# A change to a kernel

A Trainium2 kernel in raw Bass for eight cores. Each change is traced through the code before it is run; then its result is given, and at the end why.

## The inputs

From the reference program:

~~~python
D_MODEL = 1024
BATCH = 16
SEQ = 4096
DEPTH = 1
GRID_W = 64
CTX_LEN = 256
POOL_WIDTH = 512
POOL_WINDOWS = (2, 4, 8, 16)
POOL_GROUPS = len(POOL_WINDOWS)
POOL_GC = POOL_WIDTH // POOL_GROUPS
N_HEADS = 16
N_KV_HEADS = 4
GROUP = N_HEADS // N_KV_HEADS
HEAD_DIM = 64
ATTN_WIDTH = N_HEADS * HEAD_DIM
KV_WIDTH = N_KV_HEADS * HEAD_DIM
WINDOW = 128
Q_BLOCK = 128
ROPE_BASE = 10000.0
ROPE_AXIS_DIM = HEAD_DIM // 2
EPS = 1e-6
NEG_INF = -1e30
SPLITS = (POOL_WIDTH, POOL_WIDTH, ATTN_WIDTH, KV_WIDTH, KV_WIDTH, ATTN_WIDTH, 2 * D_MODEL)
IN_WIDTH = POOL_WIDTH * 2 + ATTN_WIDTH * 2 + KV_WIDTH * 2 + 2 * D_MODEL
K_OFF = 2 * POOL_WIDTH + ATTN_WIDTH
V_OFF = K_OFF + KV_WIDTH
kernel_name = "hybrid_pool_window_gqa_dit_block"
def setup_inputs(seed: int = 0) -> dict:
    key = jax.random.key(seed)
    ks = jax.random.split(key, 16)
    f32 = jnp.float32
    nrm = lambda k, shp, s: jax.random.normal(k, shp, f32) * s
    return {
        "x": nrm(ks[0], (BATCH, SEQ, D_MODEL), 1.0),
        "c": nrm(ks[1], (BATCH, D_MODEL), 1.0),
        "ctx": nrm(ks[2], (BATCH, CTX_LEN, D_MODEL), 1.0),
        "c_ctx": nrm(ks[3], (D_MODEL,), 1.0),
        "w_mod": nrm(ks[4], (DEPTH, D_MODEL, 3 * D_MODEL), 0.5 * D_MODEL ** -0.5),
        "b_mod": nrm(ks[5], (DEPTH, 3 * D_MODEL), 0.02),
        "norm_pre_g": 1.0 + nrm(ks[6], (DEPTH, D_MODEL), 0.05),
        "norm_post_g": 1.0 + nrm(ks[7], (DEPTH, D_MODEL), 0.05),
        "w_in": nrm(ks[8], (DEPTH, D_MODEL, IN_WIDTH), D_MODEL ** -0.5),
        "pool_w": nrm(ks[9], (DEPTH, POOL_GROUPS, POOL_GC, POOL_GC), POOL_GC ** -0.5),
        "pool_scale": 0.5 + nrm(ks[10], (DEPTH, POOL_WIDTH), 0.1),
        "sink": nrm(ks[11], (DEPTH, N_HEADS), 0.5),
        "w_branch_a": nrm(ks[12], (DEPTH, POOL_WIDTH, D_MODEL), POOL_WIDTH ** -0.5),
        "w_branch_b": nrm(ks[13], (DEPTH, ATTN_WIDTH, D_MODEL), ATTN_WIDTH ** -0.5),
        "w_out": nrm(ks[14], (DEPTH, D_MODEL, D_MODEL), D_MODEL ** -0.5),
    }
~~~

## The kernel

This version passes the check below. Parts that the changes do not touch are left out, as marked.

~~~python
import numpy as np
from contextlib import ExitStack
import concourse.bass as bass
import concourse.mybir as mybir
from concourse.ap import AP
from concourse.bass_utils import run_bass_kernel_spmd
F32 = mybir.dt.float32
BF16 = mybir.dt.bfloat16
AF = mybir.ActivationFunctionType
ALU = mybir.AluOpType
D = 1024
NCORES = 8
BPC = 2
# ... lines 14 to 26 left out
class Tracker:
# ... lines 28 to 33 left out
    def _need(self, eng, ev, waits):
# ... lines 35 to 44 left out
    def _apply_waits(self, eng, waits):
# ... lines 46 to 54 left out
    def emit(self, eng, fn, reads=(), writes=(), inc=True, dma_sem=None):
# ... lines 56 to 61 left out
        for b in reads:
            self._need(eng, b.last_w, waits)
            if b.excl:
                for r in b.readers:
                    if r[0] != eng:
                        self._need(eng, r, waits)
        for b in writes:
            self._need(eng, b.last_w, waits)
            for r in b.readers:
                self._need(eng, r, waits)
        self._apply_waits(eng, waits)
        if dma_sem is not None:
# ... lines 74 to 89 left out
        self.ops[eng].append((sorted(waits.items()), fn, incspec))
        return ev
    def barrier(self):
        allv = dict(self.count)
        for eng in ENGINES:
            waits = {}
            for key, val in allv.items():
                if val > 0 and self.known[eng].get(key, 0) < val:
                    if eng == "pe" and key == "pe":
                        continue
                    waits[key] = val
            self._apply_waits(eng, waits)
            if waits:
                self.ops[eng].append((sorted(waits.items()), None, None))
    def final_wait(self, eng, keys):
        waits = {k: self.count[k] for k in keys if self.count.get(k, 0) > 0}
        self._apply_waits(eng, waits)
        self.ops[eng].append((sorted(waits.items()), None, None))
    def replay_engine(self, eng, eobj, sems):
        for waits, fn, incspec in self.ops[eng]:
# ... lines 110 to 145 left out
    return np.concatenate([mid.reshape(128, 512), edge.reshape(128, 128)], axis=1).astype(np.float32)
def build_program(L, STOP=0):
    NT = L // 128
    nc = bass.Bass("TRN2", target_bir_lowering=False)
    def din(name, shape):
        return nc.dram_tensor(name, list(shape), F32, kind="ExternalInput").ap()
# ... lines 152 to 168 stand in the diff
    band_d = din("band", [128, 640])
    y_d = nc.dram_tensor("y", [BPC, L, D], F32, kind="ExternalOutput").ap()
    ggs_d = nc.dram_tensor("gg_scr", [BPC, D], F32, kind="ExternalOutput").ap()
    tr = Tracker()
    E = tr.emit
    es = ExitStack()
    semkeys = list(ENGINES)
    def pstep(t):
        return t[:].ap[0][0]
    def view(t, off, dims):
        a = t[:]
        return AP(a.tensor, a.offset + off, [[a.ap[0][0], 128]] + [list(d) for d in dims])
    def pview(t, p0, pn, off, dims):
        a = t[p0:p0 + pn]
        return AP(a.tensor, a.offset + off, [[a.ap[0][0], pn]] + [list(d) for d in dims])
# ... lines 184 to 195 stand in the diff
        sh = sb("sh", [128, 32], F32)
        gg = sb("gg", [128, D], F32)
        esink = sb("esink", [128, 16], F32)
# ... lines 199 to 208 left out
        def next_bank():
            j = min((q for q in range(NPB) if q not in busy), key=lambda q: pbuf[q].touch)
            claim([j])
            return pball[:, j * 512:(j + 1) * 512], pbuf[j]
# ... lines 213 to 216 left out
        def hold_pair():
            j, bufs = next_pair()
# ... lines 219 to 222 left out
        def pbv(j, off, dims):
            return view(pball, j * 512 + off, dims)
        B = {}
        def bf(name):
            if name not in B:
                B[name] = Buf(name)
            return B[name]
        dma_sems = []
        def dsem(name):
            if name not in dma_sems:
                dma_sems.append(name)
            return name
        E("pool", lambda e: e.memset(mh[:], -0.5), writes=[bf("mh")])
# ... lines 236 to 361 stand in the diff
        yb = sb("yb", [128, D], BF16)
        krot = sb("krot", [128, 256], BF16)
        rt1 = sb("rt1", [128, 512], F32)
        rt2 = sb("rt2", [128, 512], F32)
        qT = sb("qT", [128, 8, 128], BF16)
# ... lines 367 to 384 stand in the diff
        c_eps1 = float(D * EPS)
        c_eps2 = float(D * 16.0 * EPS)
        work = []
        for b in range(BPC):
            for t in range(2):
                work.append(("ctx", b, t))
# ... lines 391 to 407 stand in the diff
            xt = xs_[k % NX]
            xb = bf(f"xt{k % NX}")
            E("act", lambda e: e.activation(out=xsb[:], in_=xt[:], func=AF.Square, accum_out=small[:, 0:1]),
              reads=[xb], writes=[bf("xsb"), bf("ss")])
            E("dve", lambda e: e.tensor_scalar_add(out=small[:, 1:2], in0=small[:, 0:1], scalar1=c_eps1), reads=[bf("ss")], writes=[bf("ssb")])
            E("pool", lambda e: e.tensor_tensor(out=small[:, 2:3], in0=small[:, 1:2], in1=mh[:], op=ALU.pow),
              reads=[bf("ssb"), bf("mh")], writes=[bf("rstd")])
        def norm_scale(k):
            if k >= NW:
                return
            xt = xs_[k % NX]
            E("act", lambda e: e.activation(out=xsb[:], in_=xt[:], func=AF.Copy, scale=small[:, 2:3]),
              reads=[bf(f"xt{k % NX}"), bf("rstd")], writes=[bf("xsb")])
        def turn(name, out, src, reads, writes):
            E("sp", lambda e: e.dma_start_transpose(out=out, in_=src), reads=reads, writes=writes, dma_sem=dsem("t_" + name))
        def norm_T(k):
            if k >= NW:
                return
            h3 = k % 3
            turn(f"x{h3}", hT[h3][:], xsb[:], [bf("xsb")], [bf(f"hT{h3}_{c}") for c in range(8)])
        def modulate(k):
            if k >= NW:
                return
            h3 = k % 3
            j = 2 if work[k][0] == "ctx" else work[k][1]
            for c in range(8):
# ... lines 434 to 459 stand in the diff
        def v_copy(pb, pbb, dst, dbuf):
            E("act", lambda e: e.activation(out=dst, in_=AP(pb.tensor, pb.offset + 256, [pb.ap[0], [64, 4], [1, 64]]), func=AF.Copy),
# ... lines 462 to 469 stand in the diff
            turn(f"k{ring}", kT[ring][:], krot[:], [bf("krot")], [bf(f"kT{ring}")])
        def do_xa(k):
            ring = k % NR
# ... lines 473 to 485 stand in the diff
        pt_next = [0]
        late_out = []
        def attend(k):
            _, b, i = work[k]
            ring, rprev, rnext = k % NR, (k - 1) % NR, (k + 1) % NR
            slot = k % NX
            h3 = k % 3
# ... lines 493 to 501 left out
            def qk(*which):
                todo = [(p, name) for p, name in which if name in blocks]
                got = []
                for p, name in todo:
                    kt, kb, koff, kpitch, _, _, _, _ = blocks[name]
# ... lines 507 to 525 left out
            def pv(p):
                j, bufs = hold_pair()
                names = list(held[p])
                for par in range(2):
                    for r in range(4):
                        for ti, name in enumerate(names):
                            _, _, _, _, vt, vb, voff, _ = blocks[name]
# ... lines 533 to 544 left out
                E("pool", lambda e: e.tensor_tensor(out=view(Gbr, 0, [[256, 2], [64, 4], [1, 64]]), in0=view(Gb, p * 512, [[64, 2], [128, 4], [1, 64]]),
                                                    in1=view(small, d0 + 8, [[4, 2], [1, 4], [0, 64]]), op=ALU.mult),
                  reads=[bf(f"Gb{p}"), bf(f"rec{p}")], writes=[bf("Gbr")])
                def fin():
                    release(j)
                    E("dve", lambda e: e.tensor_tensor(out=view(yb, p * 512, [[64, 2], [128, 4], [1, 64]]), in0=pbv(j, 0, [[512, 2], [128, 4], [1, 64]]),
# ... lines 551 to 579 stand in the diff
                for g in range(4):
                    def mm(rs, c0, c1, boff, start, stop, g=g):
                        E("pe", lambda e: e.matmul(out=pb[:, g * 128 + c0:g * 128 + c1], lhsT=xa[rs][:, g * 128:(g + 1) * 128],
                                                   rhs=band[:, boff:boff + c1 - c0], start=start, stop=stop),
# ... lines 584 to 592 left out
                        mm(ring, 0, 128, mid, True, False)
                    if i > 0:
# ... lines 595 to 607 stand in the diff
                pa, pab = next_bank()
                for c4 in range(4):
                    cd = rd * 4 + c4
                    for c in range(4):
# ... lines 612 to 631 stand in the diff
                j, bufs = hold_pair()
# ... lines 633 to 641 stand in the diff
                E("pool", lambda e: e.tensor_tensor(out=small[:, 6:7], in0=small[:, 5:6], in1=mh[:], op=ALU.pow),
                  reads=[bf("ss2s"), bf("mh")], writes=[bf("r2")])
                def fin():
                    release(j)
                    for nb in range(2):
# ... lines 647 to 650 left out
                        E("pool", lambda e, nb=nb, sc_=sc_: e.tensor_tensor(out=xs_[slot][:, nb * 512:(nb + 1) * 512], in0=xs_[slot][:, nb * 512:(nb + 1) * 512],
                                                                           in1=sc_[:], op=ALU.add),
                          reads=[scb, bf(f"xt{slot}")], writes=[bf(f"xt{slot}")])
                    E("sp", lambda e: e.dma_start(out=y_d[b, i * 128:(i + 1) * 128, :], in_=xs_[slot][:]), reads=[bf(f"xt{slot}")],
                      writes=[bf(f"xt{slot}")], dma_sem=dsem(f"d_y{slot}"))
# ... lines 656 to 740 stand in the diff
            attend(k)
        tr.final_wait("sp", [k for k in dma_sems if k.startswith("d_y")])
        print("sbuf remaining", nc.sbuf_bytes_remaining, {e: len(tr.ops[e]) for e in ENGINES})
        sems = {}
        for k in list(ENGINES) + dma_sems:
            sems[k] = es.enter_context(nc.semaphore(k))
        with nc.Block() as block:
            @block.sync
            def _(e):
                tr.replay_engine("sp", e, sems)
            @block.scalar
            def _(e):
                tr.replay_engine("act", e, sems)
            @block.vector
            def _(e):
                tr.replay_engine("dve", e, sems)
            @block.gpsimd
            def _(e):
                tr.replay_engine("pool", e, sems)
            @block.tensor
            def _(e):
                tr.replay_engine("pe", e, sems)
    return nc
def _prep_shared(w_mod, b_mod, norm_pre_g, norm_post_g, w_in, pool_w, pool_scale, sink, w_branch_a, w_branch_b, w_out, L):
# ... lines 765 to 767 left out
    colperm = (hp[:, None] * 64 + np.arange(64)[None, :]).reshape(-1)
    xa_c = w_in[:, 0:512]
    ga_c = w_in[:, 512:1024]
    q_c = w_in[:, 1024:2048][:, colperm]
    k_c = w_in[:, 2048:2304]
# ... lines 773 to 793 stand in the diff
        "band": band_tables(),
    }
    return shared
_PROGRAMS = {}
def kernel_impl(x, c, ctx, c_ctx, w_mod, b_mod, norm_pre_g, norm_post_g, w_in, pool_w, pool_scale,
# ... lines 799 to 803 left out
    Bn, L, _ = x.shape
# ... lines 805 to 813 left out
        cT = np.ascontiguousarray(c3.reshape(4, 8, 128).transpose(2, 1, 0).reshape(128, 32))
# ... lines 815 to 827 left out
~~~

## The check

Each version is built for the chip and then run in the instruction-level simulator with its race detector on. The run must end, and the outputs must be finite and agree with the reference within bounds. A version can fail by a data race, a semaphore race, a deadlock, NaN or inf, wrong values, a read of memory that it has not written, or a refusal by the build. The simulator fills memory that was never written with NaN and refuses most reads of bytes that still belong to an earlier tile.

## Change 1, to the kernel above

~~~diff
--- before.py
+++ after.py
@@ -152,17 +152,10 @@
     x_d = din("x", [BPC, L, D])
     ctx_d = din("ctx", [BPC, CTX, D])
     cT_d = din("cT", [128, 32])
-    wtok_d = din("w_tok", [D, 3072])
-    wfeat_d = din("w_feat", [D, 2560])
-    wa_d = din("w_a", [512, D])
-    wb_d = din("w_b", [D, D])
-    wout_d = din("w_o", [D, D])
+    wall_d = din("w_all", [16, 128, 4096])
     poolw_d = din("pool_w", [128, 512])
-    wmod_d = din("w_mod", [D, 3072])
-    bmodT_d = din("b_modT", [128, 16])
-    bgate_d = din("b_gate", [1, D])
-    gpreT_d = din("g_preT", [128, 8])
-    gpost_d = din("g_post", [1, D])
+    wmod_d = din("w_mod", [6, 128, 4096])
+    cst_d = din("cst", [128, 44])
     pscale_d = din("pool_scale", [1, 512])
     sink_d = din("sink", [1, 16])
     rope_d = din("rope", [NT, 128, 128])
@@ -184,12 +177,10 @@
     with es:
         def sb(name, shape, dt, stack=es):
             return stack.enter_context(nc.sbuf_tensor("s_" + name, list(shape), dt))
-        Wtok = sb("Wtok", [128, 8, 3072], BF16)
-        Wfeat = sb("Wfeat", [128, 8, 2560], BF16)
+        W = sb("W", [128, 11, 8, 512], BF16)
         Wa = sb("Wa", [128, 4, D], BF16)
-        Wb = sb("Wb", [128, 8, D], BF16)
-        Wo = sb("Wo", [128, 8, D], BF16)
-        Wp = sb("Wp", [128, 4, 128], BF16)
+        Wb = sb("Wb", [128, 2, 8, 512], BF16)
+        Wo = sb("Wo", [128, 2, 8, 512], BF16)
         band = sb("band", [128, 640], BF16)
         mh = sb("mh", [128, 1], F32)
         gs = sb("gs", [128, 32], F32)
@@ -236,126 +227,11 @@
         def ld(dst_ap, src_ap, bname):
             s_ = dsem("d_" + bname)
             E("sp", lambda e: e.dma_start(out=dst_ap, in_=src_ap), writes=[bf(bname)], dma_sem=s_)
-        with ExitStack() as ps_:
-            NS = 5
-            stg = [sb(f"stg{i}", [128, 1536], F32, ps_) for i in range(NS)]
-            pscl = sb("pscl", [128, 512], F32, ps_)
-            sinkb = sb("sinkb", [128, 16], F32, ps_)
-            ld(pscl[:], pscale_d.partition_broadcast(128), "pscl")
-            ld(sinkb[:], sink_d.partition_broadcast(128), "sinkb")
-            cast_rr = {"i": 0, "s": 0}
-            def load_cast(dst_ap, src_ap, n, dst_buf, mul_ap=None):
-                si = cast_rr["s"] % NS
-                cast_rr["s"] += 1
-                sbuf_ = bf(f"stg{si}")
-                s_ = dsem(f"d_stg{si}")
-                E("sp", lambda e: e.dma_start(out=stg[si][:, 0:n], in_=src_ap), writes=[sbuf_], dma_sem=s_)
-                if mul_ap is not None:
-                    E("dve", lambda e: e.tensor_tensor(out=dst_ap, in0=stg[si][:, 0:n], in1=mul_ap, op=ALU.mult),
-                      reads=[sbuf_, bf("pscl")], writes=[dst_buf])
-                    return
-                ci = cast_rr["i"] % 2
-                cast_rr["i"] += 1
-                if ci == 0:
-                    E("dve", lambda e: e.tensor_copy(out=dst_ap, in_=stg[si][:, 0:n]), reads=[sbuf_], writes=[dst_buf])
-                else:
-                    E("act", lambda e: e.activation(out=dst_ap, in_=stg[si][:, 0:n], func=AF.Copy), reads=[sbuf_], writes=[dst_buf])
-            for k in range(8):
-                for h in range(2):
-                    load_cast(Wtok[:, k, h * 1536:(h + 1) * 1536], wtok_d[k * 128:(k + 1) * 128, h * 1536:(h + 1) * 1536], 1536, bf("Wtok"))
-            for k in range(8):
-                for h in range(2):
-                    load_cast(Wfeat[:, k, h * 1280:(h + 1) * 1280], wfeat_d[k * 128:(k + 1) * 128, h * 1280:(h + 1) * 1280], 1280, bf("Wfeat"))
-            for k in range(4):
-                load_cast(Wa[:, k, :], wa_d[k * 128:(k + 1) * 128, :], 1024, bf("Wa"))
-            for k in range(8):
-                load_cast(Wb[:, k, :], wb_d[k * 128:(k + 1) * 128, :], 1024, bf("Wb"))
-            for k in range(8):
-                load_cast(Wo[:, k, :], wout_d[k * 128:(k + 1) * 128, :], 1024, bf("Wo"))
-            load_cast(view(Wp, 0, [[1, 512]]), poolw_d, 512, bf("Wp"), mul_ap=pscl[:])
-            load_cast(band[:], band_d, 640, bf("band"))
-            E("act", lambda e: e.activation(out=esink[:], in_=sinkb[:], func=AF.Exp), reads=[bf("sinkb")], writes=[bf("esink")])
-            tr.barrier()
-        with ExitStack() as ps_:
-            wst = [sb(f"wst{i}", [128, 8, 512], F32, ps_) for i in range(2)]
-            cT = sb("cT", [128, 32], F32, ps_)
-            th = sb("th", [128, 32], F32, ps_)
-            sc = sb("sc", [128, 32], F32, ps_)
-            screp = [sb(f"screp{j}", [128, 8, 128], F32, ps_) for j in range(BPC)]
-            mT = sb("mT", [128, 64], F32, ps_)
-            bmodT = sb("bmodT", [128, 16], F32, ps_)
-            gpreT = sb("gpreT", [128, 8], F32, ps_)
-            bgate = sb("bgate", [128, D], F32, ps_)
-            gpost = sb("gpost", [128, D], F32, ps_)
-            gtmp = sb("gtmp", [128, 512], F32, ps_)
-            ggt1 = sb("ggt", [128, D], F32, ps_)
-            ggt = [ggt1, ggt1]
-            ld(cT[:], cT_d, "cT")
-            def load_wmod(blk):
-                wi = blk % 2
-                E("sp", lambda e: e.dma_start(
-                    out=wst[wi][:], in_=wmod_d[:, blk * 512:(blk + 1) * 512].rearrange("(k p) n -> p k n", p=128)),
-                  writes=[bf(f"wst{wi}")], dma_sem=dsem(f"d_wst{wi}"))
-            load_wmod(0)
-            load_wmod(1)
-            ld(bmodT[:], bmodT_d, "bmodT")
-            ld(gpreT[:], gpreT_d, "gpreT")
-            ld(bgate[:], bgate_d.partition_broadcast(128), "bgate")
-            ld(gpost[:], gpost_d.partition_broadcast(128), "gpost")
-            E("act", lambda e: e.activation(out=th[:], in_=cT[:], func=AF.Tanh, scale=0.5), reads=[bf("cT")], writes=[bf("th")])
-            E("dve", lambda e: e.scalar_tensor_tensor(out=sc[:], in0=th[:], scalar=1.0, in1=cT[:], op0=ALU.add, op1=ALU.mult),
-              reads=[bf("th"), bf("cT")], writes=[bf("sc")])
-            E("dve", lambda e: e.tensor_scalar_mul(out=sc[:], in0=sc[:], scalar1=0.5), reads=[bf("sc")], writes=[bf("sc")])
-            for j in range(BPC):
-                E("dve", lambda e, j=j: e.tensor_copy(out=screp[j][:], in_=view(sc, j, [[4, 8], [0, 128]])),
-                  reads=[bf("sc")], writes=[bf(f"screp{j}")])
-            psA, psAb = next_bank()
-            psG = [[next_bank() for nb in range(2)] for j in range(BPC)]
-            for blk in range(6):
-                wi = blk % 2
-                if blk < 4:
-                    for cc in range(4):
-                        ch = blk * 4 + cc
-                        for k in range(8):
-                            E("pe", lambda e, wi=wi, cc=cc, ch=ch, k=k: e.matmul(
-                                out=psA[:, ch * 4:(ch + 1) * 4], lhsT=wst[wi][:, k, cc * 128:(cc + 1) * 128],
-                                rhs=sc[:, k * 4:(k + 1) * 4], start=(k == 0), stop=(k == 7)),
-                              reads=[bf(f"wst{wi}"), bf("sc")], writes=[psAb], inc=(k == 7))
-                else:
-                    nb = blk - 4
-                    for j in range(BPC):
-                        pg, pgb = psG[j][nb]
-                        for k in range(8):
-                            E("pe", lambda e, wi=wi, j=j, k=k, pg=pg: e.matmul(
-                                out=pg[:, :], lhsT=screp[j][:, k, :], rhs=wst[wi][:, k, :], start=(k == 0), stop=(k == 7)),
-                              reads=[bf(f"wst{wi}"), bf(f"screp{j}")], writes=[pgb], inc=(k == 7))
-                if blk + 2 < 6:
-                    load_wmod(blk + 2)
-            E("dve", lambda e: e.tensor_tensor(out=view(mT, 0, [[4, 16], [1, 4]]), in0=view(psA, 0, [[4, 16], [1, 4]]),
-                                               in1=view(bmodT, 0, [[1, 16], [0, 4]]), op=ALU.add),
-              reads=[psAb, bf("bmodT")], writes=[bf("mT")])
-            E("dve", lambda e: e.tensor_copy(out=sh[:], in_=mT[:, 0:32]), reads=[bf("mT")], writes=[bf("sh")])
-            E("dve", lambda e: e.scalar_tensor_tensor(out=view(gs, 0, [[4, 8], [1, 4]]), in0=view(mT, 32, [[4, 8], [1, 4]]), scalar=1.0,
-                                                      in1=view(gpreT, 0, [[1, 8], [0, 4]]), op0=ALU.add, op1=ALU.mult),
-              reads=[bf("mT"), bf("gpreT")], writes=[bf("gs")])
-            E("dve", lambda e: e.tensor_scalar_mul(out=gs[:], in0=gs[:], scalar1=32.0), reads=[bf("gs")], writes=[bf("gs")])
-            E("dve", lambda e: e.tensor_scalar_mul(out=gpost[:], in0=gpost[:], scalar1=32.0), reads=[bf("gpost")], writes=[bf("gpost")])
-            for j in range(BPC):
-                for nb in range(2):
-                    pg, pgb = psG[j][nb]
-                    E("dve", lambda e, pg=pg, nb=nb: e.tensor_tensor(out=gtmp[:], in0=pg[:, :], in1=bgate[:, nb * 512:(nb + 1) * 512], op=ALU.add),
-                      reads=[pgb, bf("bgate")], writes=[bf("gtmp")])
-                    E("pool", lambda e, j=j, nb=nb: e.tensor_tensor(out=ggt[j][:, nb * 512:(nb + 1) * 512], in0=gtmp[:],
-                                                                 in1=gpost[:, nb * 512:(nb + 1) * 512], op=ALU.mult),
-                      reads=[bf("gtmp"), bf("gpost")], writes=[bf("ggt")])
-                E("sp", lambda e, j=j: e.dma_start(out=ggs_d[j:j + 1, :], in_=ggt[j][0:1, :]), reads=[bf("ggt")], writes=[bf("ggs")],
-                  dma_sem=dsem(f"d_ggs{j}"))
-            tr.barrier()
-        NX = 3
+        NX = 4
         NR = 3
         NPT = 6
         xs_ = [sb(f"xt{i}", [128, D], F32) for i in range(NX)]
-        ropet = [sb(f"ropet{i}", [128, 128], F32) for i in range(NX)]
+        ropet = [sb(f"ropet{i}", [128, 128], F32) for i in range(2)]
         xsb = sb("xsb", [128, D], BF16)
         hT = [sb(f"hT{i}", [128, 8, 128], BF16) for i in range(3)]
         qrot = sb("qrot", [128, D], BF16)
@@ -367,18 +243,89 @@
         kT = [sb(f"kT{i}", [128, 2, 128], BF16) for i in range(NR)]
         Vr = [sb(f"Vr{i}", [128, 4, 66], BF16) for i in range(NR)]
         xa = [sb(f"xa{i}", [128, 512], BF16) for i in range(NR)]
-        ttmp = sb("ttmp", [128, 512], BF16)
         Gb = sb("Gb", [128, D], BF16)
         Gbr = sb("Gbr", [128, 512], F32)
         Ga = sb("Ga", [128, 512], BF16)
-        Tm = sb("Tm", [128, 3, 512], BF16)
+        Tm = sb("Tm", [128, 4, 512], BF16)
         PT = [sb(f"PT{i}", [128, 2, 512], BF16) for i in range(NPT)]
         pooled = sb("pooled", [128, 512], BF16)
         ybT = sb("ybT", [128, 8, 128], BF16)
         mgT = sb("mgT", [128, 8, 128], BF16)
-        mu = [sb(f"mu{i}", [128, 512], F32) for i in range(2)]
+        mu = sb("mu", [128, 512], F32)
         mv = sb("mv", [128, 512], F32)
         small = sb("small", [128, 64], F32)
+        def as32(t, off, dims):
+            a = t[:].bitcast(F32)
+            return AP(a.tensor, a.offset + off, [[a.ap[0][0], 128]] + [list(d) for d in dims])
+        PRE = [bf("mu")]
+        cT, th, sc, mT, cst, ggT, sinkb = (view(mu, o, [[1, n]]) for o, n in ((0, 32), (32, 32), (64, 32), (96, 32), (128, 44), (192, 32), (224, 16)))
+        bmodT, gpreT, gpostT, sel = (lambda d, o=o, st=st: view(mu, 128 + o, d) for o, st in ((0, 0), (24, 0), (32, 0), (40, 0)))
+        mgb = [bf("mgT0"), bf("mgT1")]
+        def pre(eng, fn, reads=(), writes=(), **kw):
+            return E(eng, fn, reads=list(reads) + PRE, writes=writes, **kw)
+        pre("sp", lambda e: e.dma_start(out=cst, in_=cst_d), writes=[bf("cst")], dma_sem=dsem("d_cst"))
+        pre("sp", lambda e: e.dma_start(out=cT, in_=cT_d), writes=[bf("cT")], dma_sem=dsem("d_cT"))
+        E("pool", lambda e: e.memset(as32(mgT, 0, [[1, 512]]), 0.0), writes=mgb)
+        wst = [(Wb, [bf("Wb0"), bf("Wb1")]), (Wo, [bf("Wo0"), bf("Wo1")])]
+        def load_wmod(blk):
+            t, bufs = wst[blk % 2]
+            E("sp", lambda e: e.dma_start(out=as32(t, 0, [[1, 4096]]), in_=wmod_d[blk]), writes=bufs, dma_sem=dsem(f"d_wst{blk % 2}"))
+        def wload(idx, dst, names, after=()):
+            E("pool", lambda e: e.dma_start(out=dst, in_=wall_d[idx]), reads=[bf(n) for n in after], writes=[bf(n) for n in names],
+              dma_sem=dsem(f"w{idx}"))
+        def wmod_block(blk):
+            t, bufs = wst[blk % 2]
+            pb, pbb = next_bank()
+            for k in range(8):
+                p0 = 64 * (k % 2)
+                E("pe", lambda e, k=k, p0=p0: e.matmul(out=pb[p0:p0 + 64, :], lhsT=as32(mgT, k * 64, [[1, 64]]), rhs=as32(t, k * 512, [[1, 512]]),
+                                                       start=(k < 2), stop=(k >= 6)),
+                  reads=bufs + mgb, writes=[pbb], inc=(k == 7))
+            mt, mtb = (mv, bf("mv")) if blk % 2 or blk > 3 else (Gbr, bf("Gbr"))
+            E("dve", lambda e: e.tensor_copy(out=mt[:], in_=pb), reads=[pbb], writes=[mtb])
+            ps, psb = next_bank()
+            for cc in range(4):
+                pre("pe", lambda e, cc=cc: e.matmul(out=ps[:, cc * 4:cc * 4 + 4], lhsT=mt[:, cc * 128:(cc + 1) * 128], rhs=sel([[1, 4]]), start=True, stop=True),
+                    reads=[mtb, bf("cst")], writes=[psb], inc=(cc == 3))
+            pv3 = AP(ps.tensor, ps.offset, [ps.ap[0], [4, 4], [1, 4]])
+            bm = AP(mu[:].tensor, mu[:].offset + 128 + blk * 4, [[mu[:].ap[0][0], 128], [1, 4], [0, 4]])
+            half = blk % 2
+            if blk < 2:
+                pre("dve", lambda e: e.tensor_tensor(out=view(sh, half * 16, [[4, 4], [1, 4]]), in0=pv3, in1=bm, op=ALU.add),
+                    reads=[psb, bf("cst")], writes=[bf(f"sh{half}")])
+                return
+            pre("dve", lambda e: e.tensor_tensor(out=view(mu, 96 + half * 16, [[4, 4], [1, 4]]), in0=pv3, in1=bm, op=ALU.add),
+                reads=[psb, bf("cst")], writes=[bf(f"mT{half}")])
+            if blk < 4:
+                g_ = view(gs, half * 16, [[4, 4], [1, 4]])
+                pre("dve", lambda e: e.scalar_tensor_tensor(out=g_, in0=view(mu, 96 + half * 16, [[4, 4], [1, 4]]), scalar=1.0,
+                                                            in1=view(mu, 128 + 24 + half * 4, [[1, 4], [0, 4]]), op0=ALU.add, op1=ALU.mult),
+                    reads=[bf(f"mT{half}"), bf("cst")], writes=[bf(f"gs{half}")])
+                pre("dve", lambda e: e.tensor_scalar_mul(out=g_, in0=g_, scalar1=32.0), reads=[bf(f"gs{half}")], writes=[bf(f"gs{half}")])
+                return
+            pre("dve", lambda e: e.scalar_tensor_tensor(out=view(mu, 192 + half * 16, [[4, 4], [1, 4]]), in0=view(mu, 96 + half * 16, [[4, 4], [1, 4]]), scalar=32.0,
+                                                        in1=view(mu, 128 + 32 + half * 4, [[1, 4], [0, 4]]), op0=ALU.mult, op1=ALU.mult),
+                reads=[bf(f"mT{half}"), bf("cst")], writes=[bf(f"ggT{half}")])
+        def store_gate():
+            for j in range(BPC):
+                pre("sp", lambda e, j=j: e.dma_start(out=ggs_d[j].rearrange("(c p) -> p c", p=128), in_=view(mu, 192 + j, [[4, 8]])),
+                    reads=[bf("ggT0"), bf("ggT1")], writes=[bf(f"ggs{j}")], dma_sem=dsem(f"d_ggs{j}"))
+        def load_gate(b):
+            E("sp", lambda e: e.dma_start(out=gg[:], in_=ggs_d[b:b + 1, :].partition_broadcast(128)),
+              reads=[bf(f"ggs{b}")], writes=[bf("gg")], dma_sem=dsem("d_gg"))
+        def fold():
+            E("dve", lambda e: e.tensor_tensor(out=pooled[:], in0=as32(yb, 0, [[1, 512]]), in1=as32(ybT, 0, [[1, 512]]), op=ALU.mult),
+              reads=[bf("yb0"), bf("yb1"), bf("ybT0"), bf("ybT1")], writes=[bf("pooled")])
+            for k in range(8):
+                pb, pbb = next_bank()
+                for g in range(4):
+                    E("pe", lambda e, k=k, g=g: e.matmul(out=pb[:, g * 128:(g + 1) * 128], lhsT=view(Wo, g * 1024 + k * 128, [[1, 128]]),
+                                                         rhs=pooled[:, g * 128:(g + 1) * 128], start=True, stop=True),
+                      reads=[bf("Wo0"), bf("pooled")], writes=[pbb], inc=(g == 3))
+                if k % 2:
+                    E("dve", lambda e, k=k: e.tensor_copy(out=W[:, 3, k, :], in_=pb), reads=[pbb], writes=[bf("W3")])
+                else:
+                    E("act", lambda e, k=k: e.activation(out=W[:, 3, k, :], in_=pb, func=AF.Copy), reads=[pbb], writes=[bf("W3")])
         for i in range(NR):
             E("pool", lambda e, i=i: e.memset(Vr[i][:, :, 64:66], 1.0), writes=[bf(f"Vr{i}")])
         E("pool", lambda e: e.memset(vc[:, :, :, 64:66], 1.0), writes=[bf("vc")])
@@ -391,17 +338,19 @@
             for i in range(NT):
                 work.append(("lat", b, i))
         NW = len(work)
+        loaded = set()
         def issue_load(k):
-            if k >= NW:
+            if k >= NW or k in loaded:
                 return
+            loaded.add(k)
             kind, b, i = work[k]
             slot = k % NX
             src = ctx_d if kind == "ctx" else x_d
             E("sp", lambda e: e.dma_start(out=xs_[slot][:], in_=src[b, i * 128:(i + 1) * 128, :]),
               writes=[bf(f"xt{slot}")], dma_sem=dsem(f"d_x{slot}"))
             if kind == "lat":
-                E("sp", lambda e: e.dma_start(out=ropet[slot][:], in_=rope_d[i]), writes=[bf(f"ropet{slot}")],
-                  dma_sem=dsem(f"d_rope{slot}"))
+                E("sp", lambda e: e.dma_start(out=ropet[k % 2][:], in_=rope_d[i]), writes=[bf(f"ropet{k % 2}")],
+                  dma_sem=dsem(f"d_rope{k % 2}"))
         def norm_stat(k):
             if k >= NW:
                 return
@@ -434,26 +383,26 @@
                 E("dve", lambda e, c=c: e.tensor_scalar(out=hT[h3][:, c, :], in0=hT[h3][:, c, :],
                                                         scalar1=gs[:, c * 4 + j:c * 4 + j + 1], scalar2=sh[:, c * 4 + j:c * 4 + j + 1],
                                                         op0=ALU.mult, op1=ALU.add),
-                  reads=[bf(f"hT{h3}_{c}"), bf("gs"), bf("sh")], writes=[bf(f"hT{h3}_{c}")])
+                  reads=[bf(f"hT{h3}_{c}"), bf(f"gs{c // 4}"), bf(f"sh{c // 4}")], writes=[bf(f"hT{h3}_{c}")])
         def proj_tok(k, nb):
             pb, pbb = next_bank()
             h3 = k % 3
             for c in range(8):
-                E("pe", lambda e, c=c: e.matmul(out=pb, lhsT=hT[h3][:, c, :], rhs=Wtok[:, c, nb * 512:(nb + 1) * 512],
+                E("pe", lambda e, c=c: e.matmul(out=pb, lhsT=hT[h3][:, c, :], rhs=W[:, nb, c, :],
                                                 start=(c == 0), stop=(c == 7)),
-                  reads=[bf(f"hT{h3}_{c}"), bf("Wtok")], writes=[pbb], inc=(c == 7))
+                  reads=[bf(f"hT{h3}_{c}"), bf(f"W{nb}")], writes=[pbb], inc=(c == 7))
             return pb, pbb
         def rope(pb, pbb, nheads, rslot, out_t, out_off, out_buf):
             n = nheads * 64
-            rb = bf(f"ropet{rslot}")
-            cc = view(ropet[rslot], 0, [[0, nheads], [1, 64]])
+            rb = bf(f"ropet{rslot % 2}")
+            cc = view(ropet[rslot % 2], 0, [[0, nheads], [1, 64]])
             po = pb.offset
             E("dve", lambda e: e.tensor_tensor(out=view(rt1, 0, [[64, nheads], [1, 64]]), in0=AP(pb.tensor, po, [pb.ap[0], [64, nheads], [1, 64]]), in1=cc, op=ALU.mult),
               reads=[pbb, rb], writes=[bf("rt1")])
             for a in range(2):
                 E("dve", lambda e, a=a: e.tensor_tensor(out=view(rt2, 32 * a, [[64, nheads], [16, 2], [1, 16]]),
                                                         in0=AP(pb.tensor, po + 32 * a + 16, [pb.ap[0], [64, nheads], [-16, 2], [1, 16]]),
-                                                        in1=view(ropet[rslot], 64 + 32 * a, [[0, nheads], [16, 2], [1, 16]]), op=ALU.mult),
+                                                        in1=view(ropet[rslot % 2], 64 + 32 * a, [[0, nheads], [16, 2], [1, 16]]), op=ALU.mult),
                   reads=[pbb, rb], writes=[bf(f"rt2_{a}")])
             E("pool", lambda e: e.tensor_tensor(out=out_t[:, out_off:out_off + n], in0=rt1[:, 0:n], in1=rt2[:, 0:n], op=ALU.add),
               reads=[bf("rt1"), bf("rt2_0"), bf("rt2_1")], writes=[out_buf])
@@ -462,8 +411,8 @@
               reads=[pbb], writes=[dbuf])
         def do_kv(k):
             ring = k % NR
-            pb, pbb = proj_tok(k, 2)
-            rope(pb, pbb, 4, k % NX, krot, 0, bf("krot"))
+            pb, pbb = proj_tok(k, 0)
+            rope(pb, pbb, 4, k, krot, 0, bf("krot"))
             v_copy(pb, pbb, Vr[ring][:, :, 0:64], bf(f"Vr{ring}"))
         def do_kT(k):
             ring = k % NR
@@ -473,13 +422,13 @@
             pb, pbb = proj_tok(k, 3)
             E("act", lambda e: e.activation(out=xa[ring][:], in_=pb, func=AF.Copy), reads=[pbb], writes=[bf(f"xa{ring}")])
         def do_q(k, nb):
-            pb, pbb = proj_tok(k, nb)
-            rope(pb, pbb, 8, k % NX, qrot, nb * 512, bf(f"qrot{nb}"))
+            pb, pbb = proj_tok(k, 1 + nb)
+            rope(pb, pbb, 8, k, qrot, nb * 512, bf(f"qrot{nb}"))
         def do_qT(k, nb):
             turn(f"q{nb}", qT[:, nb * 4:nb * 4 + 4, :], qrot[:, nb * 512:(nb + 1) * 512], [bf(f"qrot{nb}")], [bf(f"qT{nb}")])
         def stage_ctx(k):
             t = work[k][2]
-            pb, pbb = proj_tok(k, 2)
+            pb, pbb = proj_tok(k, 0)
             E("act", lambda e: e.activation(out=krot[:], in_=AP(pb.tensor, pb.offset, [pb.ap[0], [1, 256]]), func=AF.Copy), reads=[pbb], writes=[bf("krot")])
             v_copy(pb, pbb, vc[:, t, :, 0:64], bf("vc"))
             turn("kc", kTc[:, :, t * 128:(t + 1) * 128], krot[:], [bf("krot")], [bf("kTc")])
@@ -551,29 +500,28 @@
                                                        in1=view(Gbr, 0, [[256, 2], [64, 4], [1, 64]]), op=ALU.mult),
                       reads=bufs + [bf("Gbr")], writes=[bf(f"yb{p}")])
                 return fin
-            def feat_group(ch0):
+            def feat_group(blk):
                 pb, pbb = next_bank()
                 for c4 in range(4):
-                    ch = ch0 + c4
                     for c in range(8):
-                        E("pe", lambda e, c4=c4, ch=ch, c=c: e.matmul(
-                            out=pb[:, c4 * 128:(c4 + 1) * 128], lhsT=Wfeat[:, c, ch * 128:(ch + 1) * 128], rhs=hT[h3][:, c, :],
+                        E("pe", lambda e, c4=c4, c=c: e.matmul(
+                            out=pb[:, c4 * 128:(c4 + 1) * 128], lhsT=W[:, blk, c, c4 * 128:(c4 + 1) * 128], rhs=hT[h3][:, c, :],
                             start=(c == 0), stop=(c == 7)),
-                          reads=[bf(f"hT{h3}_{c}"), bf("Wfeat")], writes=[pbb], inc=(c == 7 and c4 == 3))
+                          reads=[bf(f"hT{h3}_{c}"), bf(f"W{blk}")], writes=[pbb], inc=(c == 7 and c4 == 3))
                 return pb, pbb
             def silu_gate(pb, pbb, dst, dbuf):
-                E("act", lambda e: e.activation(out=ttmp[:], in_=pb, func=AF.Tanh, scale=0.5), reads=[pbb], writes=[bf("ttmp")])
-                E("dve", lambda e: e.scalar_tensor_tensor(out=dst, in0=ttmp[:], scalar=1.0, in1=pb, op0=ALU.add, op1=ALU.mult),
-                  reads=[bf("ttmp"), pbb], writes=[dbuf])
+                E("act", lambda e: e.activation(out=dst, in_=pb, func=AF.Tanh, scale=0.5), reads=[pbb], writes=[dbuf])
+                E("dve", lambda e: e.scalar_tensor_tensor(out=dst, in0=dst, scalar=1.0, in1=pb, op0=ALU.add, op1=ALU.mult),
+                  reads=[dbuf, pbb], writes=[dbuf])
             def do_gb(nb):
                 pb, pbb = proj_tok(k, 4 + nb)
                 silu_gate(pb, pbb, Gb[:, nb * 512:(nb + 1) * 512], bf(f"Gb{nb}"))
             def do_ga():
-                pb, pbb = feat_group(0)
+                pb, pbb = feat_group(6)
                 silu_gate(pb, pbb, Ga[:], bf("Ga"))
             def do_gm(half, rd):
-                pb, pbb = feat_group(4 + half * 8 + rd * 4)
-                t = half * (1 + rd)
+                pb, pbb = feat_group(7 + half + 2 * rd)
+                t = half * 2 + rd
                 E("act", lambda e: e.activation(out=Tm[:, t, :], in_=pb, func=AF.Tanh, scale=0.5), reads=[pbb], writes=[bf(f"Tm{t}")])
             def do_pool1():
                 pb, pbb = next_bank()
@@ -595,13 +543,6 @@
                         mm(rprev, 0, 8, edge + 16, False, i == NT - 1)
                     if i < NT - 1:
                         mm(rnext, 120, 128, edge + 24, False, True)
-                E("dve", lambda e: e.tensor_copy(out=pooled[:], in_=pb), reads=[pbb], writes=[bf("pooled")])
-            def do_pool2():
-                pb, pbb = next_bank()
-                for g in range(4):
-                    E("pe", lambda e, g=g: e.matmul(out=pb[:, g * 128:(g + 1) * 128], lhsT=Wp[:, g, :], rhs=pooled[:, g * 128:(g + 1) * 128],
-                                                    start=True, stop=True),
-                      reads=[bf("pooled"), bf("Wp")], writes=[pbb], inc=(g == 3))
                 E("dve", lambda e: e.tensor_tensor(out=pooled[:], in0=pb, in1=Ga[:], op=ALU.mult),
                   reads=[pbb, bf("Ga")], writes=[bf("pooled")])
             def do_A(rd):
@@ -612,20 +553,21 @@
                         E("pe", lambda e, c4=c4, cd=cd, c=c: e.matmul(out=pa[:, c4 * 128:(c4 + 1) * 128], lhsT=Wa[:, c, cd * 128:(cd + 1) * 128],
                                                                      rhs=pooled[:, c * 128:(c + 1) * 128], start=(c == 0), stop=(c == 3)),
                           reads=[bf("pooled"), bf("Wa")], writes=[pab], inc=(c == 3 and c4 == 3))
-                E("dve", lambda e: e.scalar_tensor_tensor(out=mu[rd][:], in0=Tm[:, 0, :], scalar=1.0, in1=pa, op0=ALU.add, op1=ALU.mult),
-                  reads=[bf("Tm0"), pab], writes=[bf(f"mu{rd}")])
+                first = [bf(n) for n in ("cst", "ggT0", "ggT1", "mT0", "mT1")] if b == 0 and i == 0 else []
+                E("dve", lambda e: e.scalar_tensor_tensor(out=mu[:], in0=Tm[:, rd, :], scalar=1.0, in1=pa, op0=ALU.add, op1=ALU.mult),
+                  reads=[bf(f"Tm{rd}"), pab], writes=[bf("mu")] + first)
             def do_B(rd):
                 pbk, pbkb = next_bank()
                 for c4 in range(4):
                     cd = rd * 4 + c4
                     for c in range(8):
-                        E("pe", lambda e, c4=c4, cd=cd, c=c: e.matmul(out=pbk[:, c4 * 128:(c4 + 1) * 128], lhsT=Wb[:, c, cd * 128:(cd + 1) * 128],
+                        E("pe", lambda e, c4=c4, cd=cd, c=c: e.matmul(out=pbk[:, c4 * 128:(c4 + 1) * 128], lhsT=Wb[:, rd, c, c4 * 128:(c4 + 1) * 128],
                                                                      rhs=ybT[:, c, :], start=(c == 0), stop=(c == 7)),
-                          reads=[bf(f"ybT{c // 4}"), bf("Wb")], writes=[pbkb], inc=(c == 7 and c4 == 3))
-                E("dve", lambda e: e.scalar_tensor_tensor(out=mv[:], in0=Tm[:, 1 + rd, :], scalar=1.0, in1=pbk, op0=ALU.add, op1=ALU.mult),
-                  reads=[bf(f"Tm{1 + rd}"), pbkb], writes=[bf("mv")])
-                E("pool", lambda e: e.tensor_tensor(out=view(mgT, rd * 512, [[1, 512]]), in0=mu[rd][:], in1=mv[:], op=ALU.add),
-                  reads=[bf(f"mu{rd}"), bf("mv")], writes=[bf(f"mgT{rd}")])
+                          reads=[bf(f"ybT{c // 4}"), bf(f"Wb{rd}")], writes=[pbkb], inc=(c == 7 and c4 == 3))
+                E("dve", lambda e: e.scalar_tensor_tensor(out=mv[:], in0=Tm[:, 2 + rd, :], scalar=1.0, in1=pbk, op0=ALU.add, op1=ALU.mult),
+                  reads=[bf(f"Tm{2 + rd}"), pbkb], writes=[bf("mv")])
+                E("pool", lambda e: e.tensor_tensor(out=view(mgT, rd * 512, [[1, 512]]), in0=mu[:], in1=mv[:], op=ALU.add),
+                  reads=[bf("mu"), bf("mv")], writes=[bf(f"mgT{rd}")])
             def do_ybT(p):
                 turn(f"y{p}", ybT[:, p * 4:p * 4 + 4, :], yb[:, p * 512:(p + 1) * 512], [bf(f"yb{p}")], [bf(f"ybT{p}")])
             def do_out():
@@ -633,9 +575,9 @@
                 for kh in range(2):
                     for nb in range(2):
                         for c in range(4 * kh, 4 * kh + 4):
-                            E("pe", lambda e, nb=nb, c=c: e.matmul(out=pbv(j, nb * 512, [[1, 512]]), lhsT=mgT[:, c, :], rhs=Wo[:, c, nb * 512:(nb + 1) * 512],
+                            E("pe", lambda e, nb=nb, c=c: e.matmul(out=pbv(j, nb * 512, [[1, 512]]), lhsT=mgT[:, c, :], rhs=Wo[:, nb, c, :],
                                                                    start=(c == 0), stop=(c == 7)),
-                              reads=[bf(f"mgT{c // 4}"), bf("Wo")], writes=[bufs[nb]], inc=(c == 7))
+                              reads=[bf(f"mgT{c // 4}"), bf(f"Wo{nb}")], writes=[bufs[nb]], inc=(c == 7))
                 E("act", lambda e: e.activation(out=xsb[:], in_=pbv(j, 0, [[1, 1024]]), func=AF.Square, accum_out=small[:, 3:4]),
                   reads=bufs, writes=[bf("xsb"), bf("ss2")])
                 E("dve", lambda e: e.tensor_scalar_add(out=small[:, 5:6], in0=small[:, 3:4], scalar1=c_eps2), reads=[bf("ss2")], writes=[bf("ss2s")])
@@ -656,85 +598,154 @@
                 return fin
             prior = late_out.pop() if late_out else None
             fin = None
-            qk((0, "self"), (0, "prev"))
+            early = b == 0 and i < 2
+            def AB(rd):
+                if prior:
+                    prior[0](rd)
+                    prior[1](rd)
+            issue_load(k + 2)
+            qk((0, "self"), (0, "c0"))
+            if not early:
+                AB(0)
             if nk is not None:
                 do_kv(nk)
                 do_kT(nk)
-            if prior:
-                prior[0](0)
-            qk((0, "c0"), (0, "c1"))
-            if prior:
-                prior[0](1)
+            qk((0, "c1"), (0, "prev"))
+            if not early:
+                AB(1)
             if nk is not None:
                 do_q(nk, 0)
+            if prior and not early:
+                fin = prior[2]()
             qk((0, "next"), (1, "self"))
-            if prior:
-                fin = prior[1]()
             if nk is not None:
                 do_q(nk, 1)
             do_gb(0)
+            if early and i == 0:
+                wload(9, W[:, 9], ["W9"])
+                wload(10, W[:, 10], ["W10"])
+                load_wmod(4)
+                load_wmod(5)
             if fin is not None:
                 fin()
-            issue_load(k + 2)
-            fin0 = pv(0)
             if nk is not None:
                 do_qT(nk, 0)
                 do_xa(nk)
+            fin0 = pv(0)
             qk((1, "prev"), (1, "c0"))
+            do_gb(1)
             fin0()
-            do_ybT(0)
-            do_gb(1)
+            if not early or i == 0:
+                do_ybT(0)
             qk((1, "c1"), (1, "next"))
             if nk is not None:
                 do_qT(nk, 1)
             do_ga()
-            do_pool1()
-            do_gm(0, 0)
-            fin1 = pv(1)
-            do_pool2()
-            norm_stat(k + 2)
-            do_gm(1, 0)
-            fin1()
-            do_ybT(1)
-            do_A(0)
-            norm_scale(k + 2)
-            norm_T(k + 2)
-            do_gm(0, 1)
-            do_A(1)
-            do_gm(1, 1)
-            modulate(k + 2)
-            late_out.append((do_B, do_out))
+            if early and i == 0:
+                wload(11, Wa[:], ["Wa"])
+            if early and i == 1:
+                wmod_block(4)
+                wload(12, Wb[:, 0], ["Wb0"])
+                wload(13, Wb[:, 1], ["Wb1"])
+                wmod_block(5)
+                wload(14, Wo[:, 0], ["Wo0"])
+                wload(15, Wo[:, 1], ["Wo1"])
+                store_gate()
+                load_gate(0)
+                norm_stat(k + 2)
+                norm_scale(k + 2)
+                norm_T(k + 2)
+                modulate(k + 2)
+                fin1 = pv(1)
+                fin1()
+                AB(0)
+                AB(1)
+                do_ybT(0)
+                do_ybT(1)
+                do_pool1()
+                prior[2]()()
+                do_gm(0, 0)
+                do_gm(1, 0)
+                do_gm(0, 1)
+                do_gm(1, 1)
+            else:
+                do_pool1()
+                do_gm(0, 0)
+                norm_stat(k + 2)
+                fin1 = pv(1)
+                do_gm(1, 0)
+                fin1()
+                do_ybT(1)
+                norm_scale(k + 2)
+                norm_T(k + 2)
+                do_gm(0, 1)
+                do_gm(1, 1)
+                modulate(k + 2)
+            late_out.append((do_A, do_B, do_out))
             if nk is None:
-                late_out.pop()
-                do_B(0)
-                do_B(1)
-                do_out()()
-        def fetch(k):
-            issue_load(k)
+                prior = late_out.pop()
+                AB(0)
+                AB(1)
+                prior[2]()()
+        def norm(k):
             norm_stat(k)
             norm_scale(k)
             norm_T(k)
-            modulate(k)
+        issue_load(0)
+        load_wmod(0)
         issue_load(1)
-        fetch(0)
-        norm_stat(1)
-        norm_scale(1)
-        norm_T(1)
-        modulate(1)
+        load_wmod(1)
+        issue_load(2)
+        pre("sp", lambda e: e.dma_start(out=sinkb, in_=sink_d.partition_broadcast(128)), writes=[bf("sinkb")], dma_sem=dsem("d_sink"))
+        E("sp", lambda e: e.dma_start(out=as32(yb, 0, [[1, 512]]), in_=poolw_d), writes=[bf("yb0"), bf("yb1")], dma_sem=dsem("d_poolw"))
+        E("sp", lambda e: e.dma_start(out=as32(ybT, 0, [[1, 512]]), in_=pscale_d.partition_broadcast(128)), writes=[bf("ybT0"), bf("ybT1")], dma_sem=dsem("d_pscl"))
+        pre("act", lambda e: e.activation(out=th, in_=cT, func=AF.Tanh, scale=0.5), reads=[bf("cT")], writes=[bf("th")])
+        pre("dve", lambda e: e.scalar_tensor_tensor(out=sc, in0=th, scalar=1.0, in1=cT, op0=ALU.add, op1=ALU.mult),
+            reads=[bf("th"), bf("cT")], writes=[bf("sc")])
+        pre("dve", lambda e: e.tensor_scalar_mul(out=as32(mgT, 0, [[64, 8], [1, 4]]), in0=view(mu, 64, [[4, 8], [1, 4]]), scalar1=0.5),
+            reads=[bf("sc")], writes=mgb)
+        pre("act", lambda e: e.activation(out=esink[:], in_=sinkb, func=AF.Exp), reads=[bf("sinkb")], writes=[bf("esink")])
+        for kk in range(3):
+            norm(kk)
+        wmod_block(0)
+        load_wmod(2)
+        wmod_block(1)
+        load_wmod(3)
+        issue_load(3)
+        wload(0, W[:, 0], ["W0"], after=["Wb0"])
+        wload(1, W[:, 1], ["W1"])
+        wload(2, W[:, 2], ["W2"])
+        wmod_block(2)
+        wmod_block(3)
+        wload(3, Wo[:, 0], ["Wo0"])
+        E("pool", lambda e: e.dma_start(out=band[:], in_=band_d), writes=[bf("band")], dma_sem=dsem("d_band"))
+        for kk in range(3):
+            modulate(kk)
         for k in range(NW):
             kind, b, i = work[k]
             if kind == "ctx":
-                if i == 0:
-                    E("sp", lambda e, b=b: e.dma_start(out=gg[:], in_=ggs_d[b:b + 1, :].partition_broadcast(128)),
-                      reads=[bf("ggs")], writes=[bf("gg")], dma_sem=dsem("d_gg"))
+                issue_load(k + 2)
+                if i == 0 and b > 0:
+                    load_gate(b)
                 stage_ctx(k)
-                fetch(k + 2)
+                if k:
+                    norm(k + 2)
+                    modulate(k + 2)
                 continue
             if i == 0:
                 do_kv(k)
+                do_kT(k)
+                if k == 2:
+                    wload(4, W[:, 4], ["W4"])
                 do_q(k, 0)
+                if k == 2:
+                    wload(5, W[:, 5], ["W5"])
                 do_q(k, 1)
-                do_kT(k)
+                if k == 2:
+                    wload(6, W[:, 6], ["W6"])
+                    fold()
+                    wload(7, W[:, 7], ["W7"])
+                    wload(8, W[:, 8], ["W8"])
                 do_xa(k)
                 do_qT(k, 0)
                 do_qT(k, 1)
@@ -773,21 +784,21 @@
     v_c = w_in[:, 2304:2560]
     gb_c = w_in[:, 2560:3584][:, colperm]
     gm_c = w_in[:, 3584:5632]
-    w_tok = f(np.concatenate([q_c, k_c, v_c, xa_c, gb_c], axis=1))
-    w_feat = f(np.concatenate([ga_c, gm_c], axis=1))
+    blk = lambda m: np.ascontiguousarray(m.reshape(-1, 128, m.shape[1]).transpose(1, 0, 2).reshape(128, 4096))
+    half = lambda m, n: blk(m[:, n * 512:(n + 1) * 512])
     b_mod = f(b_mod)[0]
+    wb = f(w_branch_b)[0][colperm, :]
+    wo = f(w_out)[0]
+    wm = f(w_mod)[0]
+    w_all = [blk(np.concatenate([k_c, v_c], axis=1)), half(q_c, 0), half(q_c, 1), blk(np.ascontiguousarray(xa_c.T)),
+             half(gb_c, 0), half(gb_c, 1), blk(ga_c), half(gm_c, 0), half(gm_c, 2), half(gm_c, 1), half(gm_c, 3),
+             blk(f(w_branch_a)[0]), half(wb, 0), half(wb, 1), half(wo, 0), half(wo, 1)]
+    sel = (np.arange(128)[:, None] % 64 == np.arange(4)[None, :]).astype(np.float32)
     shared = {
-        "w_tok": w_tok,
-        "w_feat": w_feat,
-        "w_a": f(w_branch_a)[0],
-        "w_b": f(f(w_branch_b)[0][colperm, :]),
-        "w_o": f(w_out)[0],
+        "w_all": np.stack(w_all),
         "pool_w": f(f(pool_w)[0].transpose(1, 0, 2).reshape(128, 512)),
-        "w_mod": f(w_mod)[0],
-        "b_modT": f(b_mod[0:2048].reshape(16, 128).T),
-        "b_gate": f(b_mod[2048:3072].reshape(1, D)),
-        "g_preT": f(f(norm_pre_g)[0].reshape(8, 128).T),
-        "g_post": f(f(norm_post_g)[0].reshape(1, D)),
+        "w_mod": np.stack([half(wm, n) for n in range(6)]),
+        "cst": f(np.concatenate([b_mod.reshape(24, 128).T, f(norm_pre_g)[0].reshape(8, 128).T, f(norm_post_g)[0].reshape(8, 128).T, sel], axis=1)),
         "pool_scale": f(f(pool_scale)[0].reshape(1, 512)),
         "sink": f(f(sink)[0][hp].reshape(1, 16)),
         "rope": rope_tables(L),
~~~

### Trace

**Step 1. The hunks, in order.**
- Inputs: weights become `w_all` [16,128,4096], `w_mod` [6,128,4096] and `cst` [128,44].
- SBUF: `W` [128,11,8,512] replaces `Wtok`/`Wfeat`; `Wb` and `Wo` become [128,2,8,512]; `Wp` goes.
- Both staging prologues and their barriers go. `NX` 3→4, `ropet` two slots, `ttmp` gone, `Tm` four slots, `mu` one buffer. `pre`, `wmod_block`, `store_gate`, `load_gate` and `fold` are added.
- `issue_load` gains `loaded`; ropes use `k % 2`.
- `modulate`, `proj_tok`, `do_kv`, `do_q` and `stage_ctx` get new indices and buffer names.
- `feat_group`, `do_gm`, `do_A`, `do_B` and `do_out` are re-indexed, and `silu_gate` works in place in `dst`. `do_pool2` is folded into W[:,3].
- `attend` defers A and B into the next tile, with special paths for i = 0 and 1 of b = 0. The prologue and main loop are rewritten.
- Host: weights are packed to match.

**Step 2. Space.** `W` takes 90112 bytes, equal to 49152 + 40960 before. The other permanent changes are +4096 (xt), −512 (ropet), −1024 (ttmp), +1024 (Tm), −2048 (mu) and −1024 (Wp), a growth of 512 bytes. The omitted allocations (lines 199 to 208) prevent a complete total.

**Step 3. Modulation.** Is `mgT` large enough as fp32? It holds 1024 bf16, so 512 fp32, which is 8 chunks of 64 columns. It is memset to zero and four columns per chunk are then filled. In `wmod_block`, even k writes partitions 0–63 and odd k writes 64–127, with `start=(k < 2)`. The zero region is bank × written quadrants, so the k = 1 start leaves partitions 0–63 alone. `sel` sums rows j and 64+j. Blocks 0 and 1 give `sh0`/`sh1`, 2 and 3 give `gs0`/`gs1`, which `modulate` reads by `c // 4`. The values hold.

**Step 4. Small regions inside `mu`.** cT 0–31, th 32–63, sc 64–95, mT 96–127, cst 128–171, ggT 192–223, sinkb 224–239: no overlap. Could `do_A` overwrite them while `store_gate` still reads? Every `pre` reads `bf("mu")`, and `do_A` writes `mu`, so it waits for those readers. At k=3 `store_gate()` is emitted before `AB(0)`. Closed by `reads=list(reads) + PRE`.

**Step 5. Weight slots.** Wo holds wmod 1, then 3, then xa^T by `wload(3, Wo[:, 0], ["Wo0"])`, then wmod 5, then w_out. Each load writes the same Buf names that the matmuls read, so it waits for them. `feat_group(7 + half + 2 * rd)` gives 7, 8, 9, 10, and the host places gm blocks 0, 2, 1, 3 there, so the columns agree. The f32→bf16 loads go through Pool, where the Trainium skill's DMA page puts casts.

**Step 6. Rings.** attend(2) loads item 4 into xt0 and ropet0, item 2's rope being consumed earlier. attend(4) loads item 6 into xt2, whose output was finished in attend(3). norm_T(5) writes hT2, whose last readers, the `do_gm` calls of item 2, are emitted in attend(2). `AB` runs before the next `do_pool1`, `do_gm` and `do_ybT` on both paths. For the last tile of a batch, `nk is None` drains it. These rings hold.

**Step 7. When do the lambdas run?** `emit` ends in `self.ops[eng].append((sorted(waits.items()), fn, incspec))`, and `replay_engine` later walks `for waits, fn, incspec in self.ops[eng]` inside the block. So a function is stored at emission and the names it closes over are resolved at replay. A name reassigned in a loop must be bound by a default argument, or passed to a function whose every call has its own scope. The removed code did that: `pg=pg`, `wi=wi`. The new loops need this test.
- `wmod_block`: `pb` and `ps` are assigned once per call. Each call has its own scope.
- `load_wmod`, `wload`, `issue_load`: parameters or single locals.
- `store_gate`: `j=j`.
- `AB` calls `prior` at once.
- `fold`: `pb, pbb = next_bank()` stands inside `for k in range(8)`. The matmul is `lambda e, k=k, g=g: e.matmul(out=pb[:, g * 128:(g + 1) * 128], ...)`, and the copies are `lambda e, k=k: e.tensor_copy(out=W[:, 3, k, :], in_=pb)` and its activation twin. `k` and `g` are bound, but `pb` is not.

**Step 8. The fold as replayed.** `next_bank` picks the bank with the oldest touch and claims it, so successive calls rotate over the free banks. Call the banks b0…b7, with b1 different from b0. After the loop `pb` is b7's view. At replay all 32 matmuls write b7 and all eight copies read b7. The waits were formed from `pbb`, which was passed immediately:
- PE for k=0 waits on b0's Buf and writes b7.
- ACT for k=0 waits for that PE group and reads b7.
- PE for k=1 waits on b1's history only, and also writes b7.

Does something else hold PE k=1 behind ACT k=0? Its reads are `Wo0` and `pooled`, which the copy does not write. The copy writes `W3`, which no fold matmul reads. `releases` of a held bank are not involved. So nothing orders the overwrite of b7 against the ACT read. DVE's k=1 copy has the same relation with PE k=2. The DVE and ACT copies are ordered with each other by `W3`, which does not order PE.

**Step 9. What that produces.** A PE write and an ACT read of one bank × quadrant are unordered. The PSUM page calls this a collision with error status and wrong data. Even without overlap, if PE ran ahead, W[:,3,k] would take a later k's product. Earlier banks would remain unused, but b7 is written before its read, so a never-written read does not precede this.

**Step 10. Remaining places.** `store_gate` and `load_gate` are joined by `ggs{b}`. In-place `silu_gate` is ordered through `dbuf`. Wait events come from earlier emissions, so no cycle is visible. The omitted semaphore bookkeeping shows no changed line. Shape handling of `W[:, idx]` against a [128,4096] source and the strided gate store depend on unseen builder rules; neither gives a printed ground for refusal.

**Step 11. Weighing.** The certain fault is the late-bound `pb` in `fold`: waits name eight banks while the instructions touch one. With the race detector on, PE's k=1 write against ACT's k=0 read should be reported before output values are compared. Wrong values are the secondary consequence. The forecast is a data race on PSUM.

Verdict before the run: it fails with a data race (chance of passing: 4 in 100).

### Result

The version was refused by the build.

~~~text
ValueError: Your last dimension for gg_scr ap.ap=[[1, 128], [128, 8]] isn't contiguous! This results in O(n) DMAs for 1 element each. Fix or silence with `dma_start(..., allow_slow_non_contiguous=True)` or `with nc.allow_non_contiguous_dma(reason=...)`, which add [1, 1] padding
  line 759, in build_program: @block.sync
  line 761, in _: tr.replay_engine("sp", e, sems)
  line 114, in replay_engine: ins = fn(eobj)
  line 311, in <lambda>: pre("sp", lambda e, j=j: e.dma_start(out=ggs_d[j].rearrange("(c p) -> p c", p=128), in_=view(mu, 192 + j, [[4, 8]])),
~~~

## Trying a fix

The message names the store in `store_gate`, added by this change. `ggs_d[j].rearrange("(c p) -> p c", p=128)` gives `gg_scr` the pattern [[1, 128], [128, 8]]: p steps 1, and the last dimension c steps 128, so each element is its own run. The source `view(mu, 192 + j, [[4, 8]])` strides too. A repair needs eight adjacent values per partition on both sides and feature order in DRAM. Host packing can give feature p*8+c to partition p, chunk c, in gate weights, bias and `norm_post_g`; then ggT is kept j-major and the row is split as (p c). `load_gate` and its readers stay. Silencing would leave single-element runs. The build stopped in the sync block, before PE replayed `fold`, whose late-bound `pb` Steps 7 to 9 found; it is bound here too.

~~~diff
--- before.py
+++ after.py
@@ -304,10 +304,10 @@
                 pre("dve", lambda e: e.tensor_scalar_mul(out=g_, in0=g_, scalar1=32.0), reads=[bf(f"gs{half}")], writes=[bf(f"gs{half}")])
                 return
-            pre("dve", lambda e: e.scalar_tensor_tensor(out=view(mu, 192 + half * 16, [[4, 4], [1, 4]]), in0=view(mu, 96 + half * 16, [[4, 4], [1, 4]]), scalar=32.0,
+            pre("dve", lambda e: e.scalar_tensor_tensor(out=view(mu, 192 + half * 4, [[1, 4], [8, 4]]), in0=view(mu, 96 + half * 16, [[4, 4], [1, 4]]), scalar=32.0,
                                                         in1=view(mu, 128 + 32 + half * 4, [[1, 4], [0, 4]]), op0=ALU.mult, op1=ALU.mult),
                 reads=[bf(f"mT{half}"), bf("cst")], writes=[bf(f"ggT{half}")])
         def store_gate():
             for j in range(BPC):
-                pre("sp", lambda e, j=j: e.dma_start(out=ggs_d[j].rearrange("(c p) -> p c", p=128), in_=view(mu, 192 + j, [[4, 8]])),
+                pre("sp", lambda e, j=j: e.dma_start(out=ggs_d[j].rearrange("(p c) -> p c", c=8), in_=view(mu, 192 + j * 8, [[1, 8]])),
                     reads=[bf("ggT0"), bf("ggT1")], writes=[bf(f"ggs{j}")], dma_sem=dsem(f"d_ggs{j}"))
         def load_gate(b):
@@ -320,11 +320,11 @@
                 pb, pbb = next_bank()
                 for g in range(4):
-                    E("pe", lambda e, k=k, g=g: e.matmul(out=pb[:, g * 128:(g + 1) * 128], lhsT=view(Wo, g * 1024 + k * 128, [[1, 128]]),
+                    E("pe", lambda e, k=k, g=g, pb=pb: e.matmul(out=pb[:, g * 128:(g + 1) * 128], lhsT=view(Wo, g * 1024 + k * 128, [[1, 128]]),
                                                          rhs=pooled[:, g * 128:(g + 1) * 128], start=True, stop=True),
                       reads=[bf("Wo0"), bf("pooled")], writes=[pbb], inc=(g == 3))
                 if k % 2:
-                    E("dve", lambda e, k=k: e.tensor_copy(out=W[:, 3, k, :], in_=pb), reads=[pbb], writes=[bf("W3")])
+                    E("dve", lambda e, k=k, pb=pb: e.tensor_copy(out=W[:, 3, k, :], in_=pb), reads=[pbb], writes=[bf("W3")])
                 else:
-                    E("act", lambda e, k=k: e.activation(out=W[:, 3, k, :], in_=pb, func=AF.Copy), reads=[pbb], writes=[bf("W3")])
+                    E("act", lambda e, k=k, pb=pb: e.activation(out=W[:, 3, k, :], in_=pb, func=AF.Copy), reads=[pbb], writes=[bf("W3")])
         for i in range(NR):
             E("pool", lambda e, i=i: e.memset(Vr[i][:, :, 64:66], 1.0), writes=[bf(f"Vr{i}")])
@@ -791,4 +791,5 @@
     wo = f(w_out)[0]
     wm = f(w_mod)[0]
+    wm = np.concatenate([wm[:, 0:2048], wm[:, 2048:3072].reshape(D, 128, 8).transpose(0, 2, 1).reshape(D, D)], axis=1)
     w_all = [blk(np.concatenate([k_c, v_c], axis=1)), half(q_c, 0), half(q_c, 1), blk(np.ascontiguousarray(xa_c.T)),
              half(gb_c, 0), half(gb_c, 1), blk(ga_c), half(gm_c, 0), half(gm_c, 2), half(gm_c, 1), half(gm_c, 3),
@@ -799,5 +800,5 @@
         "pool_w": f(f(pool_w)[0].transpose(1, 0, 2).reshape(128, 512)),
         "w_mod": np.stack([half(wm, n) for n in range(6)]),
-        "cst": f(np.concatenate([b_mod.reshape(24, 128).T, f(norm_pre_g)[0].reshape(8, 128).T, f(norm_post_g)[0].reshape(8, 128).T, sel], axis=1)),
+        "cst": f(np.concatenate([b_mod[0:2048].reshape(16, 128).T, b_mod[2048:3072].reshape(128, 8), f(norm_pre_g)[0].reshape(8, 128).T, f(norm_post_g)[0].reshape(128, 8), sel], axis=1)),
         "pool_scale": f(f(pool_scale)[0].reshape(1, 512)),
         "sink": f(f(sink)[0][hp].reshape(1, 16)),
~~~

The store becomes [[8, 128], [1, 8]] from eight adjacent words, and DRAM still holds features in order. ggT stays within columns 192 to 223, and `cst` still has 16 + 8 + 8 + 8 + 4 = 44 columns, so no space is added. Each `fold` instruction now uses the bank whose Buf it waits on. What remains open is the other builders, since later engines were never replayed: the `wload` sources have two dimensions against three in `W`. A pass is more likely than not. Chance of passing: 66 in 100.

The patched version passed the check.

The run confirms that the refusal is gone and that the regrouped gate values agree with the reference; the patched version was not run on a chip. The patch cures the fault and gives up only the common column order on the host: the gate columns of `w_mod`, the gate bias and `norm_post_g` are now packed differently from the rest. "A repair needs eight adjacent values per partition" is too narrow: the removed `in_=ggt[j][0:1, :]` stored a whole row. The `pb=pb` hunks were not tested alone.

## Why change 1 failed

The rule that refuses comes from the message: in raw Bass, as here, a DMA whose last dimension is strided is refused unless the call is explicitly allowed otherwise. The DMA page of the Trainium skill supplies the cost: a strided last dimension lowers to one descriptor per element. Before the change the gate was computed as a row and stored as one, so the last step was 1. The `pb=pb` edits in `fold` have no part in this message.

On a chip. The build refuses this version, so no program exists and nothing reaches a chip.

The trace in hindsight. Step 10 met the deciding line and dismissed it: "the strided gate store depend on unseen builder rules; neither gives a printed ground for refusal". It never wrote out the pattern, although the DMA page warns against just such a last dimension.

Step 11 forecast a data race, which the result does not show. It ranked by the race detector, although step 7 had found that the lambdas run at replay. Any refusal by `dma_start` comes there, ahead of the simulator.

The late-bound `pb` of steps 7 to 9 is sound reading of the code, but was not run in the failing version. The patched version does not have it, since all three lambdas bind `pb=pb`. Step 11's "eight banks" is unproven: eight calls of `next_bank()` can give eight distinct banks only if `NPB` is at least 8, and its value is not printed.

To carry over. When a change adds a DMA with a rearranged or strided DRAM side, write out its [step, count] pairs and check that the last step is 1 or that the builder's explicit allowance covers the call, as an argument or as a `with` block around it. Rank a refusal raised while instructions are built above any race that only a run can show.
